# A change to a kernel

A Trainium2 kernel in raw Bass. Each change is traced through the code before it is run; then its result is given, and at the end why.

## The inputs

From the reference program:

~~~python
D_MODEL = 1024
BATCH = 1
SEQ = 1024
DEPTH = 1
CHUNK = 64
Q_BLOCK = 128
A_HEADS = 8
A_HEAD_DIM = 64
B_Q_HEADS = 16
B_KV_HEADS = 2
B_GROUP = B_Q_HEADS // B_KV_HEADS
B_HEAD_DIM = 64
WINDOW = 128
WINDOW_CHUNKS = WINDOW // CHUNK
NUM_BUCKETS = 32
MAX_DISTANCE = 128
TOTAL_HEADS = A_HEADS + B_Q_HEADS
D_FF = 4 * D_MODEL
DEEPNORM_ALPHA = (2 * DEPTH) ** 0.25
DEEPNORM_BETA = (8 * DEPTH) ** -0.25
LN_EPS = 1e-5
NEG_INF = -1e30
A_QK_WIDTH = A_HEADS * 2 * A_HEAD_DIM
A_V_WIDTH = A_HEADS * 2 * A_HEAD_DIM
B_Q_WIDTH = B_Q_HEADS * B_HEAD_DIM
B_KV_WIDTH = B_KV_HEADS * B_HEAD_DIM
IN_WIDTH = 2 * A_QK_WIDTH + A_V_WIDTH + B_Q_WIDTH + 2 * B_KV_WIDTH + 2 * D_MODEL
kernel_name = 'hybrid_diffattn_swa_sink_gated_deepnorm'
_drawn_inputs = setup_inputs
def setup_inputs(seed: int = 0) -> dict:
    key = jax.random.key(seed)
    ks = jax.random.split(key, 24)
    nrm = jax.random.normal
    f_in = D_MODEL ** -0.5
    col_scale = jnp.concatenate([
        jnp.ones((2 * A_QK_WIDTH,)), jnp.full((A_V_WIDTH,), DEEPNORM_BETA),
        jnp.ones((B_Q_WIDTH + B_KV_WIDTH,)), jnp.full((B_KV_WIDTH,), DEEPNORM_BETA),
        jnp.ones((2 * D_MODEL,))]) * f_in
    return {
        'x': nrm(ks[0], (BATCH, SEQ, D_MODEL)),
        'ln_in_g': 1.0 + 0.02 * nrm(ks[1], (D_MODEL,)),
        'ln_in_b': 0.02 * nrm(ks[2], (D_MODEL,)),
        'rel_bias': 0.5 * nrm(ks[3], (NUM_BUCKETS, TOTAL_HEADS)),
        'w_in': nrm(ks[4], (DEPTH, D_MODEL, IN_WIDTH)) * col_scale,
        'lambda_q1': 0.1 * nrm(ks[5], (DEPTH, A_HEAD_DIM)),
        'lambda_k1': 0.1 * nrm(ks[6], (DEPTH, A_HEAD_DIM)),
        'lambda_q2': 0.1 * nrm(ks[7], (DEPTH, A_HEAD_DIM)),
        'lambda_k2': 0.1 * nrm(ks[8], (DEPTH, A_HEAD_DIM)),
        'subln_g': 1.0 + 0.02 * nrm(ks[9], (DEPTH, 2 * A_HEAD_DIM)),
        'sinks': 0.5 * nrm(ks[10], (DEPTH, B_Q_HEADS)),
        'w_branch_a': nrm(ks[11], (DEPTH, A_V_WIDTH, D_MODEL)) * (DEEPNORM_BETA * A_V_WIDTH ** -0.5),
        'w_branch_b': nrm(ks[12], (DEPTH, B_Q_WIDTH, D_MODEL)) * (DEEPNORM_BETA * B_Q_WIDTH ** -0.5),
        'w_out': nrm(ks[13], (DEPTH, D_MODEL, D_MODEL)) * (DEEPNORM_BETA * f_in),
        'ln1_g': 1.0 + 0.02 * nrm(ks[14], (DEPTH, D_MODEL)),
        'ln1_b': 0.02 * nrm(ks[15], (DEPTH, D_MODEL)),
        'w_ff1': nrm(ks[16], (DEPTH, D_MODEL, D_FF)) * (DEEPNORM_BETA * f_in),
        'w_ff2': nrm(ks[17], (DEPTH, D_FF, D_MODEL)) * (DEEPNORM_BETA * D_FF ** -0.5),
        'ln2_g': 1.0 + 0.02 * nrm(ks[18], (DEPTH, D_MODEL)),
        'ln2_b': 0.02 * nrm(ks[19], (DEPTH, D_MODEL)),
    }
def setup_inputs(seed=0):
    import zlib
    import numpy as np
    out = dict(_drawn_inputs(seed))
    spreads = {}
    factors = {'lambda_q1': 200.0,
     'lambda_k1': 5.041,
     'lambda_q2': 7.362,
     'lambda_k2': 8.0,
     'subln_g': 26.971,
     'sinks': 200.0,
     'w_branch_b': 14.882,
     'ln1_g': 7.881,
     'ln1_b': 7.885,
     'ln2_g': 24.738,
     'ln2_b': 24.024}
    for name, (base, spread) in spreads.items():
        noise = np.random.default_rng([zlib.crc32(name.encode()), seed]).standard_normal(out[name].shape)
        drawn = base * np.exp(spread * noise) if base else spread * noise
        out[name] = __import__('jax').numpy.asarray(drawn.astype(out[name].dtype))
    for name, factor in factors.items():
        out[name] = (out[name] * factor).astype(out[name].dtype)
    return out
~~~

## The kernel

This version passes the check below. Parts that the changes do not touch are left out, as marked.

~~~python
import math
from contextlib import ExitStack
import numpy as np
import concourse.bass as bass
from concourse import mybir
F32 = mybir.dt.float32
F32R = mybir.dt.float32r
ALU = mybir.AluOpType
ACT = mybir.ActivationFunctionType
P = 128
SEQ = 1024
DM = 1024
KT = DM // P
NT = SEQ // P
HALF = 512
CHUNK = 64
HD = 64
A_HEADS = 8
# ... lines 19 to 23 left out
ALPHA = 2.0 ** 0.25
# ... lines 25 to 27 left out
SCALE = HD ** -0.5
LINE = 384
NEAR = 255
Q_A, K_A, V_A, Q_B, K_B, V_B, G_A, G_B = 0, 1024, 2048, 3072, 4096, 4224, 4352, 5376
TILES = ([(k, h) for h in range(A_HEADS) for k in ("qa", "ka", "va")]
# ... lines 33 to 35 left out
TILE = {t: n for n, t in enumerate(TILES)}
# ... lines 37 to 42 left out
ORDER = [(0, 0), (1, 0), (0, 1), (1, 1)]
# ... lines 44 to 50 left out
POS = {o: g for g, o in enumerate(ORDER)}
LAST = [max(POS[(_n, 0)], POS[(_n, 1)]) for _n in range(len(TILES))]
B_GROUP = POS[(TILE[("qb", 0)], 1)]
def freed(kind_by_act, group):
    return sum((TILES[ORDER[g][0]][0] in FREED_BY_ACT) == kind_by_act for g in range(group + 1))
def count_of(kinds, group):
    return sum(TILES[ORDER[g][0]][0] in kinds for g in range(group + 1))
MLP_FREED = freed(False, 2 * FF0 - 1)
BATCHES = []
for _h in range(A_HEADS):
    for _i in range(NT):
        if _i > 0:
            BATCHES += [("pa", _h, _i - 1, b) for b in range(1 + (_i - 1) // 4)]
        elif _h > 0:
# ... lines 65 to 72 left out
SCORES = [("a", h, i, m, c) for h in range(A_HEADS) for i in range(NT) for c in range(1 + i // 4) for m in range(2)]
SCORES += [("b", s // NT, s % NT, m, 0) for s in range(B_STEPS) for m in range(2)]
SCORE = {s: n for n, s in enumerate(SCORES)}
# ... lines 76 to 84 left out
U_TAIL = {(n, half): b for b, (n, half) in zip((0, 1, 2, 3, 4, 5, 6, 11), [(n + t, half) for n in (0, 2) for t, half in FF_ORDER])}
W2_TAIL = [7, 12, 9, 14]
def program(nc, x, ln_in_g, ln_in_b, rel_bias, w_in, lambda_q1, lambda_k1, lambda_q2, lambda_k2, subln_g, sinks,
            w_branch_a, w_branch_b, w_out, ln1_g, ln1_b, w_ff1, w_ff2, ln2_g, ln2_b, bucket_onehot, identity, out):
    x_spill = nc.dram_tensor("x_spill", (SEQ, DM), F32, kind="Internal").ap()
    o_spill = nc.dram_tensor("o_spill", (SEQ, DM), F32, kind="Internal").ap()
    mix_spill = nc.dram_tensor("mix_spill", (KT, P, SEQ), F32, kind="Internal").ap()
    bias_line = nc.dram_tensor("bias_line", (A_HEADS + B_HEADS, LINE), F32, kind="Internal").ap()
    bias_rows = nc.dram_tensor("bias_rows", (A_HEADS + B_HEADS, P, LINE), F32, kind="Internal").ap()
    with ExitStack() as ctx:
        def sb(name, shape, dt=F32):
            return ctx.enter_context(nc.sbuf_tensor(name, shape, dt))
        def sem(name):
            return ctx.enter_context(nc.semaphore(name))
        y_at = -(-nc.sbuf_base // 32) * 32
        y = [sb("y_hi", [P, KT, SEQ], F32R), sb("y_lo", [P, KT, SEQ], F32R)]
        aux = [nc.alloc_sbuf_tensor_at(f"aux{i}", [P, 2, SEQ], F32, offset=y_at + (i * KT + 6) * SEQ * 4) for i in range(2)]
        hT = [sb("hT_hi", [P, KT, SEQ], F32R), sb("hT_lo", [P, KT, SEQ], F32R)]
        p_more = nc.alloc_sbuf_tensor_at("p_more", [P, 2, SEQ], F32R, offset=y_at + 4 * KT * SEQ * 4)
        res = sb("res", [P, NT, DM])
        mix = sb("mix", [P, 4, SEQ])
        w_raw = sb("w_raw", [P, KT, P])
        w = [sb("w_hi", [P, 2, KT, P], F32R), sb("w_lo", [P, 2, KT, P], F32R)]
        o_buf = sb("o_buf", [P, DM])
        bias_b_buf = sb("bias_b_buf", [P, DM])
        bias_b = [t[:, 0:768].rearrange("p (j m k) -> p j m k", j=2, m=2) for t in (bias_b_buf, o_buf)]
# ... lines 111 to 118 stand in the diff
        pT = [[t.rearrange("p (t q) -> p t q", q=P) for t in (s[:, r, :] for r in range(2))] for s in (y[1][:, 4:6, :], p_more)]
        pT_b = [[t[:, slot, 0:768] for t in y] for slot in (3, 6)]
        q_b = [t[:, 0:2, :].rearrange("p h (j q) -> p h j q", j=2) for t in y]
        s_b = mix[:, 0:2, :].rearrange("p s k -> p (s k)")[:, 0:1568].rearrange("p (s c k) -> p s c k", s=2, c=4)
        p_b = mix[:, 2:4, 0:768]
# ... lines 124 to 136 left out
        lam_rows = mix[:, 3, 600:600 + 4 * HD].rearrange("p (n d) -> p n d", n=4)
        ln_late = [o_buf[:, :], bias_b_buf[:, :]]
        y_full = [nc.alloc_sbuf_tensor_at(f"y_full{i}", [P, KT, SEQ], F32, offset=y_at + i * KT * SEQ * 4) for i in range(2)]
        (u, w2), (u_full, w2_full) = (
            [[t[:, :, :].rearrange("p s k -> p (s k)")[:, at:at + PRODUCTS * HALF].rearrange("p (s q) -> p s q", s=PRODUCTS) for t in pair]
             for at in (0, PRODUCTS * HALF)] for pair in (y, y_full))
        u_full, w2_full = u_full[1], w2_full[1]
        y_block, y_block_full = ([t[:, :, :].rearrange("p s (h q) -> p (s h) q", h=2) for t in pair] for pair in (y, y_full))
        first_sum = [t[:, 7, :].rearrange("p (t c) -> p t c", t=2) for t in y_full]
        sums_of = [[first_sum[t // 2][:, t % 2, :] for t in range(QUARTER)],
                   [mix[:, 2 + t // 2, t % 2 * HALF:(t % 2 + 1) * HALF] for t in range(QUARTER)],
                   [res[:, 4 + t, HALF:DM] for t in range(QUARTER)],
                   [res[:, 4 + t, 0:HALF] for t in range(QUARTER)],
                   [mix[:, t // 2, t % 2 * HALF:(t % 2 + 1) * HALF] for t in range(QUARTER)],
                   [res[:, t, 0:HALF] for t in range(QUARTER)],
                   [res[:, t, HALF:DM] for t in range(QUARTER)]]
# ... lines 153 to 170 left out
        banks = [ctx.enter_context(nc.psum_tensor(f"bank{i}", [P, HALF], F32)) for i in range(8)]
        GEMM, SC, TR, PV = banks[0:2], banks[2:5], banks[5:7], banks[7]
        RING = [banks[2], banks[3], banks[4], banks[7]]
# ... lines 174 to 189 left out
        raw_loaded = sem("raw_loaded")
        w_hi_done = sem("w_hi_done")
        w_lo_done = sem("w_lo_done")
        gemm_done = sem("gemm_done")
# ... lines 194 to 199 stand in the diff
        scores_done = sem("scores_done")
        scores_read = sem("scores_read")
        max_ready = sem("max_ready")
        exp_done = sem("exp_done")
# ... lines 204 to 220 left out
        spilled = sem("spilled")
# ... lines 222 to 263 left out
        def w_source(kind, n):
            cols = {"qa": Q_A, "ka": K_A, "va": V_A, "kb": K_B, "vb": V_B, "ga": G_A, "gb": G_B}
            if kind == "qb":
                src = w_in[0].rearrange("(t p) c -> p t c", p=P)
# ... lines 268 to 273 left out
            if kind in cols:
                src = w_in[0, :, cols[kind] + n * P:cols[kind] + (n + 1) * P]
            elif kind == "ma":
                src = w_branch_a[0, :, n * P:(n + 1) * P]
            else:
                src = w_ff1[0, :, n * P:(n + 1) * P]
            src = src.rearrange("(t p) c -> p t c", p=P)
# ... lines 281 to 284 left out
        def probs_tiles(batch):
# ... lines 286 to 297 left out
            src = vT
            return [(n, src[:, (4 * batch[2] + n) * P:(4 * batch[2] + n + 1) * P]) for n in range(4)]
        def batch_views(batch, part):
            kind, n = batch[0], BATCH[batch]
            bank = TR[n % 2][:, :].rearrange("p (n q) -> p n q", q=P)
# ... lines 303 to 306 left out
            if kind == "pb":
                _, s, b = batch
                width = 512 if b == 0 else 256
                return [(pT_b[s % 2][part][:, 512 * b:512 * b + width], TR[n % 2][:, 0:width])]
            if kind == "va":
                b = batch[2]
                return [(v_a[:, 4 * b:4 * b + 4, part, :], bank[:, :, :])]
            if kind == "vb":
                tiles = slice(4 * batch[2], 4 * batch[2] + 4)
                return ([(v_main[part].rearrange("p t (g e) -> p t g e", e=HD)[:, tiles, 0:3:2, :], bank.rearrange("p t (g e) -> p t g e", g=2))]
                        + [(v_side[part][g * HD:(g + 1) * HD, tiles, g * HD:(g + 1) * HD], bank[CHUNK:P, :, g * HD:(g + 1) * HD]) for g in range(2)])
            _, t, b = batch
            dst = hT if kind == "h1" else y
            return [(dst[part][:, 4 * b:4 * b + 4, t * P:(t + 1) * P], bank[:, :, :])]
        @block.sync
        def _(sp):
            def load_weights(n):
                if n >= 1:
                    sp.wait_ge(w_lo_done, n)
                for dst, src in w_source(*TILES[n]):
                    sp.dma_start(dst, src).then_inc(raw_loaded, 16)
            def constants(signal, *pairs):
                for dst, src in pairs:
                    sp.dma_start(dst, src).then_inc(signal, 16)
# ... lines 331 to 333 left out
            for t in range(NT):
                sp.dma_start(res[:, t, :], x[0, t * P:(t + 1) * P, :]).then_inc(x_loaded[t], 16)
# ... lines 336 to 352 left out
            def load_bias_a(h):
                if h >= 2:
                    sp.wait_ge(scores_read, SCORE[("a", h - 1, 0, 0, 0)])
                sp.dma_start(bias_a[:, h % 2, SEQ - 2 * P:SEQ], skewed(h, -P, 2 * P)).then_inc(bias_loaded[h % 2], 16)
            def load_residual(t):
                sp.wait_ge(merged_lo, 2 * (t + 1))
                sp.dma_start(res[:, t, :], x_spill[t * P:(t + 1) * P, :]).then_inc(res_loaded[t], 16)
            def load_bias_b(g):
                if g == 1:
                    sp.wait_ge(sq_done, A_HEADS * NT)
                    for slot in range(4):
                        sp.wait_ge(o_stored[slot], 16 * A_HEADS * NT // 4)
                if g >= 2:
                    sp.wait_ge(scores_read, SCORE[("b", g - 1, 0, 0, 0)])
# ... lines 367 to 375 stand in the diff
                    for t in range(NT):
                        sp.wait_ge(ln_done, t + 1)
                        sp.dma_start(x_spill[t * P:(t + 1) * P, :], res[:, t, :]).then_inc(spilled, 16)
                if n in (3, 4):
                    repeat_lines(n - 2)
                if kind == "qa" and i >= 1:
# ... lines 382 to 388 left out
                if n >= 3 and TILES[n - 3][0] == "mb":
                    c = TILES[n - 3][1]
                    sp.wait_ge(freed_dve, freed(False, 2 * (n - 3) + 1))
# ... lines 392 to 395 left out
                    sp.dma_start(res[:, c, :], o_spill[c * P:(c + 1) * P, :]).then_inc(o_loaded[c], 16)
# ... lines 397 to 405 left out
                if kind == "ma" and i == 0:
                    sp.wait_ge(scores_read, SCORE[("b", B_STEPS // NT - 1, NT - 1, 1, 0)] + 1)
# ... lines 408 to 427 left out
            def load_w2(s, row):
# ... lines 429 to 433 left out
                src = ff2[:, bass.ds(at if isinstance(s, int) else sp.snap(at), 1), :]
                sp.dma_start(w2_full[:, 5 * row:5 * row + 2, :], src.rearrange("p n (h c) -> p (n h) c", h=2)).then_inc(w2_loaded[row], 16)
# ... lines 436 to 470 left out
            for t in range(NT):
                sp.wait_ge(ln_done, 2 * NT + t + 1)
                sp.dma_start(out[0, TAIL[t] * P:(TAIL[t] + 1) * P, :], res[:, TAIL[t], :]).then_inc(stored, 16)
            sp.wait_ge(stored, 16 * NT)
            sp.wait_ge(spilled, 16 * NT)
# ... lines 476 to 479 left out
        def _(pe):
            def three(bank, lhs, rhs, start, stop):
                pe.matmul(bank, lhs[0], rhs[0], start=start, stop=False)
                pe.matmul(bank, lhs[0], rhs[1], start=False, stop=False)
                return pe.matmul(bank, lhs[1], rhs[0], start=False, stop=stop)
            def group(n, half, kts=range(KT)):
                g = POS[(n, half)]
                if kts[0] == 0:
                    pe.wait_ge(w_lo_done, n + 1)
                    if g >= 2:
                        act = TILES[ORDER[g - 2][0]][0] in FREED_BY_ACT
                        pe.wait_ge(freed_act if act else freed_dve, freed(act, g - 2))
                right = y if TILES[n][0] in ("ma", "mb") else hT
                for t in kts:
                    mm = three(GEMM[g % 2][:, :], [a[:, n % 2, t, :] for a in w],
                               [a[:, t, half * HALF:(half + 1) * HALF] for a in right], t == 0, t == KT - 1)
                    if n == FF0 - 1 and half == 1 and t < KT - 1:
                        mm.then_inc(y_freed, 1)
                if kts[-1] == KT - 1:
                    mm.then_inc(gemm_done, 1)
            def transposes(batch):
                n = BATCH[batch]
                if n >= 2:
                    pe.wait_ge(tr_lo, n - 1)
# ... lines 504 to 510 stand in the diff
                    for left, right in ((0, 0), (0, 1), (1, 0)):
# ... lines 512 to 518 stand in the diff
            pe.transpose(PV[:, 0:2 * KT], gb_rows, ident[0:2 * KT, 0:2 * KT]).then_inc(gb_turned, 1)
            def turn_tokens(n):
                half, kt = n // KT, n % KT
                if n >= 2:
                    pe.wait_ge(h_full_done, n - 1)
                for t in range(4):
                    if kt == 0:
                        pe.wait_ge(ln_done, 4 * half + t + 1)
                    mm = pe.transpose(TR[n % 2][:, t * P:(t + 1) * P], res[:, 4 * half + t, kt * P:(kt + 1) * P], ident[:, :])
                mm.then_inc(h_turned, 1)
# ... lines 529 to 531 left out
            pe.matmul(SC[0][0:A_HEADS + B_HEADS, 0:LINE], table, onehot, start=True, stop=True).then_inc(line_done, 1)
# ... lines 533 to 547 left out
            def attend_a(h, i):
# ... lines 549 to 552 left out
                for t in range(i + 1):
                    pe.matmul(PV[:, 0:2 * P], pT[i % 2][0][:, t, :], v_a[:, t, :, :], start=t == 0, stop=False)
                    mm = pe.matmul(PV[:, 0:P], pT[i % 2][1][:, t, :], v_a[:, t, 0, :], start=False, stop=t == i)
                mm.then_inc(pv_done, 1)
            for h in range(A_HEADS):
                at = 0
# ... lines 559 to 567 stand in the diff
                        group(*ORDER[6 * (h + 1) + at // 2], range(at % 2 * 4, at % 2 * 4 + 4))
                        at += 1
                        if piece == 0:
                            if i >= 4:
                                block_a(1)
# ... lines 573 to 578 left out
                            if i == 1:
                                pe.wait_ge(freed_act, freed(True, LAST[TILE[("va", h)]]))
                                for b in range(2):
                                    transposes(("va", h, b))
            def group_b(piece):
                group(*ORDER[B_GROUP + piece // 2], range(piece % 2 * 4, piece % 2 * 4 + 4))
            def scores_b(s):
                g, i = s // NT, s % NT
# ... lines 587 to 593 stand in the diff
                pe.wait_ge(pb_scaled, s + 1)
                for b in range(2 if s % NT else 1):
                    transposes(("pb", s, b))
            def attend_b(s):
                i = s % NT
# ... lines 599 to 607 left out
                for n, v in enumerate(values):
                    mm = three(PV[:, 0:2 * P], v, [t[:, n * 2 * P:(n + 1) * 2 * P] for t in pT_b[s % 2]], n == 0, n == len(values) - 1)
                mm.then_inc(pv_done, 1)
            for s in range(B_STEPS):
# ... lines 612 to 621 left out
                if s == 1:
                    group_b(1)
                    attend_a(A_HEADS - 1, NT - 1)
                    pe.wait_ge(freed_act, freed(True, LAST[TILE[("vb", 0)]]))
# ... lines 626 to 632 left out
            group(TILE[("gb", 1)], 0)
            transposes_b(B_STEPS - 1)
            attend_b(B_STEPS - 2)
            group(TILE[("gb", 1)], 1)
            attend_b(B_STEPS - 1)
            for kind in ("b", "a"):
                for c in range(KT):
# ... lines 640 to 643 left out
                    for half in range(2):
                        if kind == "a" or c >= 2:
                            group(TILE[("g" + kind, c)], half)
# ... lines 647 to 650 left out
                for c in range(KT):
                    for half in range(2):
                        group(TILE[("m" + kind, c)], half)
            for at, n in enumerate(WO_ORDER):
                pe.wait_ge(merged_lo, 2 * n + 2)
                pe.wait_ge(*wo_split(n))
                for g in range(4):
                    t, half = g // 2, g % 2
                    mm = three(RING[g][:, :], [a[:, n, t * P:(t + 1) * P] for a in hT],
# ... lines 660 to 667 left out
            for t in range(2, NT):
                for half in range(2):
                    pe.wait_ge(ring_read, ring - 3)
                    for n in range(KT):
                        mm = three(RING[ring % 4][:, :], [a[:, n, t * P:(t + 1) * P] for a in hT],
# ... lines 673 to 678 left out
            def hidden(s, k, kts=range(KT)):
# ... lines 680 to 682 left out
                pe.wait_ge(freed_dve, s * 4 + (MLP_FREED + k - 1))
                if k < 2 and not (isinstance(s, int) and s in (0, FF_STEPS - 1)):
                    pe.wait_ge(ring_read, s * PER_STEP + (RING0 - 5 + k))
                for t in kts:
                    mm = three(GEMM[k % 2][:, :], [a[:, n, t, :] for a in w],
                               [a[:, t, half * HALF:(half + 1) * HALF] for a in hT], t == 0, t == KT - 1)
                if kts[-1] == KT - 1:
                    mm.then_inc(gemm_done, 1)
            def result(s):
                for i in range(PRODUCTS):
                    pe.wait_ge(w2_lo, s * PRODUCTS + (i + 1))
                    pe.wait_ge(u_lo, s * PRODUCTS + (i + 1))
                    for t in range(QUARTER):
                        j = i * QUARTER + t
                        if j in (6, 7):
                            pe.wait_ge(freed_dve, s * 4 + (MLP_FREED + j - 3))
# ... lines 699 to 701 left out
            def last_result():
                pe.wait_ge(w2_lo, FAST * PRODUCTS + 8)
                for g in range(2 * NT):
# ... lines 705 to 708 left out
                    for n in range(4):
                        mm = three(RING8[g % 6][:, :], [a[:, U_TAIL[n, t // 4], t % 4 * P:(t % 4 + 1) * P] for a in y_block],
                                   [a[:, W2_TAIL[n] + half, :] for a in y_block], n == 0, n == 3)
                    mm.then_inc(ring_done, 1)
# ... lines 713 to 729 left out
        def _(act):
            splits = [0]
            def split_weights(upto):
                while splits[0] <= min(upto, len(TILES) - 1):
# ... lines 734 to 737 left out
                    act.activation(w[0][:, n % 2], w_raw[:, :, :], ACT.Copy).then_inc(w_hi_done, 1)
                    splits[0] += 1
            def batch_hi(batch, scale=1.0):
                act.wait_ge(tr_done, BATCH[batch] + 1)
                for dst, src in batch_views(batch, 0):
                    ins = act.activation(dst, src, ACT.Copy, scale=scale)
                ins.then_inc(tr_hi, 1)
            def group_hi(n, half):
                kind, h = TILES[n]
                g = POS[(n, half)]
# ... lines 748 to 759 stand in the diff
                    act.activation(res[:, h, cols], src, ACT.Sigmoid).then_inc(freed_act, 1)
            def deviation(n):
                act.wait_ge(var_ready, n + 1)
                act.activation(std[:, n % 4:n % 4 + 1], mean_var[:, 2 * (n % 4) + 1:2 * (n % 4) + 2], ACT.Sqrt, bias=eps).then_inc(std_done, 1)
            def normed(t):
                s = t % 4
                act.wait_ge(rstd_ready, t + 1)
                act.activation(res[:, t, :], res[:, t, :], ACT.Identity, bias=neg_mean[:, s:s + 1], scale=rstd[:, s:s + 1]).then_inc(ln_done, 1)
            def tokens_hi(n):
                act.wait_ge(h_full_done, n + 1)
                act.activation(hT[0][:, n % KT, n // KT * HALF:(n // KT + 1) * HALF], h_full[:, n % 4, :], ACT.Copy).then_inc(h_hi, 1)
            def deviation_late(n, t, scratch):
                act.wait_ge(mean_ready, n - NT + 1)
                act.activation(scratch, res[:, t, :], ACT.Square, bias=neg_mean[:, n % 4:n % 4 + 1],
                               accum_out=mean_var[:, 2 * (n % 4) + 1:2 * (n % 4) + 2]).then_inc(sq_done, 1)
                act.wait_ge(sq_done, A_HEADS * NT + n - NT + 1)
                act.activation(std[:, n % 4:n % 4 + 1], mean_var[:, 2 * (n % 4) + 1:2 * (n % 4) + 2], ACT.Sqrt, bias=eps, scale=1.0 / DM).then_inc(std_done, 1)
# ... lines 777 to 786 left out
            for n in range(KT):
# ... lines 788 to 791 left out
                if n == 3:
                    act.wait_ge(line_done, 1)
                    act.activation(line_sb, SC[0][0:A_HEADS + B_HEADS, 0:LINE], ACT.Copy).then_inc(line_sb_done, 1)
# ... lines 795 to 814 left out
            def out_rows(n, h, i):
# ... lines 816 to 819 left out
                act.activation(o_rows[:, n % 4, :], o_sum[:, n % 2, 0:P], ACT.Copy, scale=inv[:, i % 4, 0:1]).then_inc(o_scaled, 1)
# ... lines 821 to 917 left out
            for kind in ("b", "a"):
# ... lines 919 to 940 left out
                for c in range(KT):
                    split_weights(TILE[("m" + kind, c)] + 1)
                    if kind == "a":
                        for half in range(2):
# ... lines 945 to 948 left out
                            cols = slice(half * HALF, (half + 1) * HALF)
# ... lines 950 to 966 left out
            def w2_high(slot):
                act.activation(w2[0][:, slot, :], w2_full[:, slot, :], ACT.Copy).then_inc(w2_hi, 1)
            def u_high(slot):
                act.activation(u[0][:, slot, :], u_full[:, slot, :], ACT.Copy).then_inc(u_hi, 1)
# ... lines 971 to 993 left out
            def w2_tail_high(n):
                act.wait_ge(w2_loaded[n % 2], 16 * (FAST + 1 + n // 2))
                for b in (W2_TAIL[n], W2_TAIL[n] + 1):
                    act.activation(y_block[0][:, b, :], y_block_full[1][:, b, :], ACT.Copy).then_inc(w2_hi, 1)
            def u_tail_high(piece):
                b = U_TAIL[piece // 4 * 2 + FF_ORDER[piece % 4][0], FF_ORDER[piece % 4][1]]
                hidden_cut(FAST, piece, y_block_full[1][:, b, :])
                act.wait_ge(freed_dve, MLP_FREED + 4 * FAST + piece + 1)
                act.activation(y_block[0][:, b, :], y_block_full[1][:, b, :], ACT.Copy).then_inc(u_hi, 1)
# ... lines 1003 to 1018 left out
        def _(pool):
            splits = [0]
            def split_weights(upto):
                while splits[0] <= min(upto, len(TILES) - 1):
                    n = splits[0]
                    pool.wait_ge(w_hi_done, n + 1)
                    for at in range(0, KT, 2):
                        ins = pool.tensor_tensor(w[1][:, n % 2, at:at + 2], w_raw[:, at:at + 2, :], w[0][:, n % 2, at:at + 2].bitcast(F32), ALU.subtract)
                    ins.then_inc(w_lo_done, 1)
                    splits[0] += 1
            def bias_a_rest(h):
                slot = h % 2
                pool.wait_ge(bias_loaded[slot], 16 * (h // 2 + 1))
                pool.tensor_copy(bias_a[:, slot, 0:SEQ - 2 * P], bias_a[:, slot, SEQ - 2 * P:SEQ - 2 * P + 1].broadcast_to([P, SEQ - 2 * P])).then_inc(bias_ready, 1)
            pool.memset(eps, EPS).then_inc(eps_ready, 1)
            split_weights(0)
            for n in range(2 * KT):
                kt, cols = n % KT, slice(n // KT * HALF, (n // KT + 1) * HALF)
                pool.wait_ge(h_hi, n + 1)
                for at in range(0, HALF, HALF // 2):
                    half_cols = slice(cols.start + at, cols.start + at + HALF // 2)
                    ins = pool.tensor_tensor(hT[1][:, kt, half_cols], h_full[:, n % 4, at:at + HALF // 2], hT[0][:, kt, half_cols].bitcast(F32), ALU.subtract)
                ins.then_inc(h_lo, 1)
            splits[0] = 2
            for n in range(2, TILE[("qb", 1)] + 1):
                split_weights(n)
                kind, i = TILES[n]
                if kind == "qa" and i >= 1 or n == 2:
                    bias_a_rest(i)
            def set_sink(s):
                pool.tensor_copy(s_b[:, s % 2, :, 192:193], sink_b[:, s // NT, :].unsqueeze(2)).then_inc(sink_set, 1)
            pool.wait_ge(tr_done, BATCH[("pa", A_HEADS - 1, NT - 2, 1)] + 1)
            set_sink(0)
            set_sink(1)
            pool.wait_ge(scores_read, SCORE[("b", 0, 0, 0, 0)])
            for part in range(2):
                pool.memset(v_side[part].bitcast(F32), 0.0).then_inc(v_zero, 1)
            for s in range(B_STEPS):
# ... lines 1057 to 1062 left out
                if s % NT:
                    pool.tensor_tensor(p_b[:, slot, HALF:768].rearrange("p (c k) -> p c k", c=4), s_b[:, slot, :, 0:CHUNK],
                                       inv4[:, slot, :].unsqueeze(2).broadcast_to([P, 4, CHUNK]), ALU.mult)
                pool.tensor_tensor(p_b[:, slot, 0:HALF].rearrange("p (c k) -> p c k", c=4), s_b[:, slot, :, CHUNK:192],
                                   inv4[:, slot, :].unsqueeze(2).broadcast_to([P, 4, P]), ALU.mult).then_inc(pb_scaled, 1)
                if s == 0:
                    pool.wait_ge(pv_done, A_HEADS * NT)
                    for part in range(2):
                        pool.memset(v_main[part][:, :, HD:P].bitcast(F32), 0.0).then_inc(v_zero, 1)
                if s + 2 < B_STEPS:
                    set_sink(s + 2)
                if s % NT in (1, 3):
                    split_weights(TILE[("qb", 0)] + s // NT * 2 + s % NT // 2 + 2)
            for n in range(TILE[("gb", 2)], TILE[("ff", 0)] + 1):
                split_weights(n)
            for n in WO_POOL:
                pool.wait_ge(wo_hi, WO_ORDER.index(n) + 1)
                for at in range(0, DM, HALF):
                    ins = pool.tensor_tensor(y[1][:, n, at:at + HALF], mix[:, n % 4, at:at + HALF], y[0][:, n, at:at + HALF].bitcast(F32), ALU.subtract)
                ins.then_inc(wo_lo[0], 1)
            pool.wait_ge(ln_in_scaled, 2)
            for t in range(ROWS_DVE, NT):
                pool.wait_ge(res_loaded[t], 16)
                for at in range(0, DM, HALF):
                    ins = pool.tensor_tensor(res[:, t, at:at + HALF], res[:, t, at:at + HALF], ln_in[0][:, at:at + HALF], ALU.mult)
                ins.then_inc(h_gained[1], 1)
                pool.wait_ge(h_gained[1], t - ROWS_DVE + 1)
                for at in range(0, DM, HALF):
                    ins = pool.tensor_tensor(res[:, t, at:at + HALF], res[:, t, at:at + HALF], ln_in[1][:, at:at + HALF], ALU.add)
                ins.then_inc(h_rows[1], 1)
            def ff1_lo(s, n):
                pool.wait_ge(w_hi_done, s * 2 + (FF0 + n + 1))
                pool.tensor_tensor(w[1][:, n % 2], w_raw[:, :, :], w[0][:, n % 2].bitcast(F32), ALU.subtract).then_inc(w_lo_done, 1)
            def w2_low(s, n, slot):
                pool.wait_ge(w2_hi, s * PRODUCTS + (n + 1))
                pool.tensor_tensor(w2[1][:, slot, :], w2_full[:, slot, :], w2[0][:, slot, :].bitcast(F32), ALU.subtract).then_inc(w2_lo, 1)
            def u_low(s, n, slot):
                pool.wait_ge(u_hi, s * PRODUCTS + (n + 1))
                pool.tensor_tensor(u[1][:, slot, :], u_full[:, slot, :], u[0][:, slot, :].bitcast(F32), ALU.subtract).then_inc(u_lo, 1)
# ... lines 1102 to 1114 left out
            def tail_low(done, n, b, signal):
                pool.wait_ge(done, FAST * PRODUCTS + n + 1)
                pool.tensor_tensor(y_block[1][:, b, :], y_block_full[1][:, b, :], y_block[0][:, b, :].bitcast(F32), ALU.subtract).then_inc(signal, 1)
# ... lines 1118 to 1136 left out
        def _(dve):
            ticks = [0]
            def link(ins):
                ticks[0] += 1
                ins.then_inc(dve_chain, 1)
                dve.wait_ge(dve_chain, ticks[0])
            def batch_lo(batch, scale=None):
                dve.wait_ge(tr_hi, BATCH[batch] + 1)
                for (dst, src), (hi, _) in zip(batch_views(batch, 1), batch_views(batch, 0)):
                    if scale is None:
                        ins = dve.tensor_tensor(dst, src, hi.bitcast(F32), ALU.subtract)
                    else:
                        ins = dve.scalar_tensor_tensor(dst, src, scale, hi.bitcast(F32), ALU.mult, ALU.subtract)
                ins.then_inc(tr_lo, 1)
            def qk_lo(n, half):
                kind, h = TILES[n]
                g = POS[(n, half)]
# ... lines 1154 to 1163 stand in the diff
                    ins = dve.bn_stats(stats[:, 6 * half:6 * half + 6], res[:, t, half * HALF:(half + 1) * HALF])
                link(ins)
                link(dve.bn_aggr(mean_var[:, 2 * s:2 * s + 2], stats))
                dve.tensor_scalar(neg_mean[:, s:s + 1], mean_var[:, 2 * s:2 * s + 1], -1.0, None, ALU.mult).then_inc(var_ready, 1)
            def scales(t):
# ... lines 1169 to 1172 left out
                dve.tensor_tensor(neg_mean[:, s:s + 1], neg_mean[:, s:s + 1], rstd[:, s:s + 1], ALU.mult).then_inc(rstd_ready, 1)
            def tokens_full(n):
# ... lines 1175 to 1178 left out
                dve.tensor_scalar(h_full[:, n % 4, :], TR[n % 2][:, :], gb_cols[:, kt:kt + 1], gb_cols[:, KT + kt:KT + kt + 1],
                                  ALU.mult, ALU.add).then_inc(h_full_done, 1)
            def centre_row(n, t, gain, dst):
                s = n % 4
                link(dve.tensor_tensor(stats[:, 2:3], stats[:, 0:1], stats[:, 1:2], ALU.add))
                dve.tensor_scalar(neg_mean[:, s:s + 1], stats[:, 2:3], -1.0 / DM, None, ALU.mult).then_inc(mean_ready, 1)
                dve.wait_ge(mean_ready, n - NT + 1)
                dve.scalar_tensor_tensor(dst, res[:, t, :], neg_mean[:, s:s + 1], gain, ALU.add, ALU.mult).then_inc(ln_gain, 1)
            def finish_row(n, t, src, shift):
# ... lines 1188 to 1191 left out
                dve.scalar_tensor_tensor(res[:, t, :], src, rstd[:, s:s + 1], shift, ALU.mult, ALU.add).then_inc(ln_done, 1)
            def row_and_sum(t, half, bank):
                cols = slice(half * HALF, (half + 1) * HALF)
                dve.tensor_tensor_reduce(out=res[:, t, cols], in0=res[:, t, cols], in1=bank, scale=1.0, scalar=0.0,
# ... lines 1196 to 1214 left out
            dve.tensor_tensor(w[1][:, 1], w_raw[:, :, :], w[0][:, 1].bitcast(F32), ALU.subtract).then_inc(w_lo_done, 1)
# ... lines 1216 to 1221 left out
            for m in range(2):
                ins = dve.tensor_tensor(lam_rows[:, 2 * m, :], lam_rows[:, 2 * m, :], lam_rows[:, 2 * m + 1, :], ALU.mult)
            link(ins)
            for m in range(2):
                ins = dve.reduce_sum(lam_e[:, m:m + 1], lam_rows[:, 2 * m, :], mybir.AxisListType.X)
            ins.then_inc(lam_dve, 1)
# ... lines 1228 to 1253 left out
            for h in range(A_HEADS):
# ... lines 1255 to 1257 left out
                for i in range(NT):
# ... lines 1259 to 1264 left out
                    for c in range(chunks):
                        for m in range(2):
                            lo, hi = c * HALF, min((c + 1) * HALF, (i + 1) * P)
# ... lines 1268 to 1303 left out
            for s in range(B_STEPS):
# ... lines 1305 to 1312 left out
                for m in range(2):
                    n = SCORE[("b", g, i, m, 0)]
                    dve.wait_ge(scores_done, n + 1)
                    for j in range(2):
                        c = 2 * j + m
                        ins = dve.tensor_tensor_reduce(out=s_b[:, slot, c, first:192], in0=SC[n % 3][:, j * 192 + first:(j + 1) * 192],
# ... lines 1319 to 1342 left out
            def gated(kind, c, half, dst):
                g = POS[(TILE[(kind, c)], half)]
                cols = slice(half * HALF, (half + 1) * HALF)
                dve.wait_ge(gemm_done, g + 1)
                dve.tensor_tensor(dst[:, c % 4 if dst is mix else c, cols], GEMM[g % 2][:, :], res[:, c, cols], ALU.mult).then_inc(freed_dve, 1)
            def merged_low(n):
                c, cols = n // 2, slice(n % 2 * HALF, (n % 2 + 1) * HALF)
                dve.wait_ge(merged_hi, n + 1)
                dve.tensor_tensor(hT[1][:, c, cols], res[:, c, cols], hT[0][:, c, cols].bitcast(F32), ALU.subtract).then_inc(merged_lo, 1)
            def over_norms(c):
                dve.wait_ge(o_loaded[c], 16)
                for h in range(A_HEADS):
                    z = res[:, c, h * P:(h + 1) * P]
                    ins = dve.tensor_scalar(z, z, sq_sum[:, c, h:h + 1], None, ALU.mult)
# ... lines 1357 to 1388 left out
            for c in range(KT):
# ... lines 1390 to 1394 left out
                for half in range(2):
                    cols = slice(half * HALF, (half + 1) * HALF)
# ... lines 1397 to 1435 left out
            def dve_step(s):
# ... lines 1437 to 1460 left out
                for j in range(PER_STEP):
                    i, total = j // QUARTER, sums_of[j // QUARTER][j % QUARTER]
                    dve.wait_ge(ring_done, s * PER_STEP + (RING0 + j + 1))
                    bank = RING8[j % 8][:, :]
                    if not isinstance(s, int):
                        ins = dve.tensor_tensor(total, total, bank, ALU.add)
                    elif i in (0, 1, 4):
                        ins = dve.tensor_copy(total, bank)
                    else:
                        ins = dve.scalar_tensor_tensor(total, total, ALPHA, bank, ALU.mult, ALU.add)
# ... lines 1471 to 1479 left out
            left, right, low_left, low_right = ([res[:, at + 2 * n:at + 2 * n + 2, cols] for n in range(2)]
# ... lines 1481 to 1524 left out
    half, exact = BUCKETS // 2, BUCKETS // 4
# ... lines 1526 to 1546 left out
~~~

## The check

Each version is built for the chip and then run in the instruction-level simulator with its race detector on. The run must end, and the outputs must be finite and agree with the reference within bounds. A version can fail by a data race, a semaphore race, a deadlock, NaN or inf, wrong values, a read of memory that it has not written, or a refusal by the build. The simulator fills memory that was never written with NaN and refuses most reads of bytes that still belong to an earlier tile.

## Change 1, to the kernel above

~~~diff
--- before.py
+++ after.py
@@ -111,8 +111,11 @@
         ident = sb("ident", [P, P])
         small = sb("small", [P, 260])
         unused = sb("unused", [P, P])
-        q = [t[:, 0:2, :] for t in y]
-        k = [t[:, 2:4, :] for t in y]
+        k_b = [t[:, 2, :] for t in y]
+        q_a = [t[:, 0:2, :] for t in y]
+        HI_ROWS, LO_ROWS = ((slice(0, HD), slice(HD, P)), (slice(HD, P), slice(0, HD)))
+        k_odd = [nc.alloc_sbuf_tensor_at(f"k_odd{i}", [P, 2, SEQ], F32R, offset=y_at + (4 * KT + 2 + 2 * i) * SEQ * 4) for i in range(2)]
+        k_a = [[[t[:, 2 + m, :] for t in y] for m in range(2)], [[t[:, m, :] for t in k_odd] for m in range(2)]]
         v_a = y[0][:, 4:6, :].rearrange("p s (t r e) -> p (s t) r e", r=2, e=P)
         v_main = [t[:, 4:6, :].rearrange("p s k -> p (s k)")[:, 0:NT * 192].rearrange("p (t c) -> p t c", t=NT) for t in y]
         v_side = [t[:, 7, :].rearrange("p (t c) -> p t c", t=NT) for t in y]
@@ -194,6 +197,7 @@
         freed_act = sem("freed_act")
         freed_dve = sem("freed_dve")
         qk_hi = sem("qk_hi")
+        k_doubled = [sem("k_doubled_left"), sem("k_doubled_right")]
         tr_done = sem("tr_done")
         tr_hi = sem("tr_hi")
         tr_lo = sem("tr_lo")
@@ -367,9 +371,26 @@
                 for j in range(2):
                     for m in range(2):
                         sp.dma_start(bias_b[g % 2][:, j, m, :], skewed(A_HEADS + 2 * g + j + 8 * m, -CHUNK, 192)).then_inc(bias_b_loaded[g % 2], 16)
+            def double_keys(h, half):
+                g = POS[(TILE[("ka", h)], half)]
+                cols = slice(half * HALF, (half + 1) * HALF)
+                sp.wait_ge(freed_dve, freed(False, g))
+                for m in range(2):
+                    for part in range(2):
+                        t = res[:, 2 + 2 * part + m, :] if h % 2 else y_full[part][:, 2 + m, :]
+                        sp.dma_start(t[LO_ROWS[m], cols], t[HI_ROWS[m], cols]).then_inc(k_doubled[half], 16)
             for n in range(2, FF0):
                 kind, i = TILES[n]
                 load_weights(n)
+                if n == 3:
+                    for half in range(2):
+                        double_keys(0, half)
+                if kind == "qa" and 2 <= i:
+                    for half in range(2):
+                        double_keys(i - 1, half)
+                if n == TILE[("kb", 0)]:
+                    for half in range(2):
+                        double_keys(A_HEADS - 1, half)
                 if n == 2:
                     sp.wait_ge(rows_dram[0], 16)
                     load_bias_a(0)
@@ -504,7 +525,7 @@
                 for at, src in probs_tiles(batch):
                     mm = pe.transpose(TR[n % 2][:, at * P:(at + 1) * P], src, ident[:, :])
                 mm.then_inc(tr_done, 1)
-            def scores(units, k_slot, pieces):
+            def scores(units, pieces):
                 if units[1] >= 3:
                     pe.wait_ge(scores_read, units[1] - 2)
                 for queries, keys, at in pieces:
@@ -512,7 +533,7 @@
                         for m in range(2):
                             rows = slice(m * HD, (m + 1) * HD)
                             mm = pe.matmul(SC[units[m] % 3][:, at:at + keys.stop - keys.start], queries[left][rows],
-                                           k[right][rows, k_slot, keys], start=not (left or right), stop=left == 1)
+                                           k_b[right][rows, keys], start=not (left or right), stop=left == 1)
                             if left == 1 and at == pieces[-1][2]:
                                 mm.then_inc(scores_done, 1)
             pe.wait_ge(gb_loaded, 3 * 16)
@@ -559,9 +580,18 @@
                 for i in range(NT):
                     if i == 0:
                         pe.wait_ge(freed_dve, freed(False, LAST[TILE[("ka", h)]]))
+                    if i % 4 == 0:
+                        pe.wait_ge(k_doubled[i // 4], 64 * (h + 1))
                     def block_a(c):
-                        scores([SCORE[("a", h, i, m, c)] for m in range(2)], h % 2,
-                               [([t[:, h % 2, i * P:(i + 1) * P] for t in q], slice(c * HALF, min((c + 1) * HALF, (i + 1) * P)), 0)])
+                        keys = slice(c * HALF, min((c + 1) * HALF, (i + 1) * P))
+                        for m in range(2):
+                            unit = SCORE[("a", h, i, m, c)]
+                            if unit >= 3:
+                                pe.wait_ge(scores_read, unit - 2)
+                            for part in range(2):
+                                mm = pe.matmul(SC[unit % 3][:, 0:keys.stop - keys.start], q_a[m][:, h % 2, i * P:(i + 1) * P],
+                                               k_a[h % 2][m][part][:, keys], start=part == 0, stop=part == 1)
+                            mm.then_inc(scores_done, 1)
                     block_a(0)
                     step = h * NT + i
                     for piece in range(HALVES[i]):
@@ -587,7 +617,7 @@
                 half, at = i // 4, i % 4 * P
                 if i % 4 == 0:
                     pe.wait_ge(freed_dve, freed(False, POS[(TILE[("qb", 2 * g + 1)], half)]))
-                scores([SCORE[("b", g, i, m, 0)] for m in range(2)], 0,
+                scores([SCORE[("b", g, i, m, 0)] for m in range(2)],
                        [([t[:, half, j, at:at + P] for t in q_b], slice(i * P - CHUNK if i else 0, (i + 1) * P), j * 192 + (0 if i else CHUNK))
                         for j in range(2)])
             def transposes_b(s):
@@ -748,12 +778,15 @@
                 act.wait_ge(gemm_done, g + 1)
                 cols = slice(half * HALF, (half + 1) * HALF)
                 src = GEMM[g % 2][:, :]
-                if kind == "qa":
-                    act.activation(q[0][:, h % 2, cols], src, ACT.Copy, scale=SCALE).then_inc(qk_hi, 1)
+                if kind in ("qa", "ka"):
+                    for m in range(2):
+                        dst = q_a[m][:, h % 2, :] if kind == "qa" else k_a[h % 2][m][0]
+                        ins = act.activation(dst[HI_ROWS[m], cols], src[HI_ROWS[m]], ACT.Copy, scale=SCALE if kind == "qa" else 1.0)
+                    ins.then_inc(qk_hi, 1)
                 elif kind == "qb":
                     act.activation(q_b[0][:, half, h % 2, :], src, ACT.Copy, scale=SCALE).then_inc(qk_hi, 1)
-                elif kind in ("ka", "kb"):
-                    act.activation(k[0][:, h % 2, cols], src, ACT.Copy).then_inc(qk_hi, 1)
+                elif kind == "kb":
+                    act.activation(k_b[0][:, cols], src, ACT.Copy).then_inc(qk_hi, 1)
                 elif kind in ("va", "vb"):
                     act.activation(vT[:, cols], src, ACT.Copy).then_inc(freed_act, 1)
                 else:
@@ -1154,10 +1187,16 @@
                 dve.wait_ge(qk_hi, count_of(("qa", "ka", "kb", "qb"), g))
                 cols = slice(half * HALF, (half + 1) * HALF)
                 if kind == "qb":
-                    hi, lo = (t[:, half, h % 2, :] for t in q_b)
+                    pieces = [[t[:, half, h % 2, :] for t in q_b] + [GEMM[g % 2][:, :]]]
+                elif kind == "kb":
+                    pieces = [[t[:, cols] for t in k_b] + [GEMM[g % 2][:, :]]]
+                elif kind == "qa":
+                    pieces = [[q_a[m][rows, h % 2, cols] for rows in (HI_ROWS[m], LO_ROWS[m])] + [GEMM[g % 2][HI_ROWS[m], :]] for m in range(2)]
                 else:
-                    hi, lo = (t[:, h % 2, cols] for t in (q if kind == "qa" else k))
-                dve.scalar_tensor_tensor(lo, GEMM[g % 2][:, :], 1.0 if kind in ("ka", "kb") else SCALE, hi.bitcast(F32), ALU.mult, ALU.subtract).then_inc(freed_dve, 1)
+                    pieces = [[t[HI_ROWS[m], cols] for t in k_a[h % 2][m]] + [GEMM[g % 2][HI_ROWS[m], :]] for m in range(2)]
+                for hi, lo, src in pieces:
+                    ins = dve.scalar_tensor_tensor(lo, src, 1.0 if kind in ("ka", "kb") else SCALE, hi.bitcast(F32), ALU.mult, ALU.subtract)
+                ins.then_inc(freed_dve, 1)
             def moments(n, t):
                 s = n % 4
                 for half in range(2):
~~~

### Trace

**Step 1. The hunks in order.**
- Views: `q`, `k` become `k_b` (y slot 2), `q_a` (y slots 0:2), `k_a` (y slots 2, 3 for even heads, `k_odd` for odd heads), plus `HI_ROWS`, `LO_ROWS`.
- Semaphores: `k_doubled[0..1]`.
- SP: `double_keys` and three call sites, at n == 3, at `qa` with i >= 2, and at `kb`.
- PE `scores`: loses `k_slot`, reads `k_b`.
- PE head loop: waits on `k_doubled`; `block_a` issues two 128-row matmuls per unit into `SC[unit % 3]`.
- PE B scores: call without a slot.
- ACT `group_hi`: two half-partition copies for `qa`/`ka`.
- DVE `qk_lo`: a list of pieces, with `freed_dve` on the last.

**Step 2. Where does `k_odd` lie?** Each [P, KT, SEQ] tensor takes 32768 bytes per partition. `p_more` at `y_at + 4 * KT * SEQ * 4` is byte 131072 past `y_at`, just after y_hi, y_lo, hT_hi and hT_lo, so it is res slots 0 and 1. `k_odd[0]` starts at 34 * 4096, res slots 2:4, and `k_odd[1]` at 36 * 4096, slots 4:6. `k_a[1][m][part]` is `k_odd[part][:, m, :]`, or res slot 2 + 2*part + m. The DMA names `res[:, 2 + 2 * part + m, :]`, the same bytes. For even heads `y_full[part][:, 2 + m, :]` matches `y[part]` slot 2 + m. No new space is taken.

**Step 3. Is the product right?** `HI_ROWS` is (0:64, 64:128) and `LO_ROWS` the reverse. For m = 0, ACT writes the high query on rows 0:64 of y_hi, and DVE writes the low part on rows 64:128 of the same tensor. For m = 1 the high part is on rows 64:128 of y_lo and the low part on rows 0:64. Each key part is on `HI_ROWS[m]`, and the DMA copies it to `LO_ROWS[m]`. A 128-row contraction gives (q_hi + q_lo)·k_part, and the two parts sum to all four products. `start=part == 0` opens the bank and part 1 accumulates. The fourth product only adds precision. Scale is SCALE for `qa` and 1 for `ka` in both engines.

**Step 4. Are the operands legal?** The DVE low write reads PSUM and SBUF on the same rows but writes 64 partitions away for `qa`. The present `vb` path already moves `bank[CHUNK:P, ...]` to `v_side[part][0:HD]` on the same engines, so 64-row shifts build and have defined results there. There is one PSUM and one SBUF tensor input, so neither the two-PSUM nor the split-quadrant SBUF case arises. The DMA moves 64 partitions SBUF to SBUF, F32 to F32, with no cast. Matmul output is at most 512 fp32, one bank.

**Step 5. Doubling counts.** For one head and half there are 2 × 2 DMAs of 16, so 64. Calls: head 0 at n = 3, head 1 at n = 6 (i = 2), up to head 6 at i = 7, then head 7 at `kb`. PE waits 64*(h+1) at i = 0 on the first semaphore and at i = 4 on the second: 64 for head 0, 256 for head 3, 512 for head 7. All eight are supplied. Keys up to (i+1)*128 for i < 4 stay within the first 512 columns, so half 1 is needed only from i = 4.

**Step 6. Can head h+1's increments meet head h's wait?** For half 0 the `ka` group of h+1 is issued by PE after the i = 0 wait, and SP waits for its `freed_dve`, so no. For half 1 the question is whether group (ka(h+1), 1) precedes the wait at i = 4. `HALVES` and the later `ORDER` lines are left out. Every `HALVES[i]` from i = 4 must be at least 1 because piece 0 holds `block_a(1)`, and a head has 12 half-groups. With the first-head order, ka half 1 is the fourth group and would end in the eighth piece. It would be early only if eight pieces fell in i < 4. This stays unproved.

**Step 7. Does SP block?** At n = 3, `load_weights(3)` needs tile 2 split, then `double_keys(0)` waits for groups 1 and 3, which use tiles 0 and 1 and hT. The spills and `load_bias_a(0)` are at n = 2, so nothing needed comes later. At n = 3i the keys of head i-1 were produced during head i-2, before PE asks for them. `load_weights(3i)` needs va(i-1) split, whose slot is freed by qa(i-1), again in head i-2. The new call stands before the printed `if kind == "qa" and i >= 1` block, so any bias wait there comes later. For `kb`, a position at tile 24, 25 or 26 needs at most tile 23's groups, done in head 6. Its exact index is left out, but the groups that PE issues during head 7 begin at tile 24 and B scores need kb at once.

**Step 8. Reuse of key bytes.** Keys of h+2 overwrite those of h during head h+1. ACT writes after `gemm_done` of a group that PE issued after head h's scores. PE had already waited for both of head h's doublings, so the DMA reads and writes are done too. `double_keys(h+2)` follows `freed_dve` of that group. During head 7 `kb` writes y slot 2, last used by head 6; head 7 reads `k_odd`. `pT_b` in y slot 3 is also after head 6. `q_b` versus `q_a` uses the same slots as the old `q`. Gates gb 0 and 1 fill res 0 and 1; gates with c >= 2 begin only after `attend_b(B_STEPS - 1)`, past head 7.

**Step 9. Is res 2:6 free when ka(1) is written?** SP reads those rows into `x_spill`, signalling `spilled`. SP issues this before tile 3's weights, but the Trainium skill's DMA page says completion is not FIFO per issuing engine. `p_more` has the same hazard: ACT first writes it for pa(0, 1), batched in step i = 2, so an ordering wait must exist in the omitted ACT lines, and a shared count is safe only at 128. If ka(1) half 0 is not the first group of head 0 and pieces are spread thinly early, it is copied after that batch. The exact line is not printed, so this is the thinnest spot.

**Step 10. Bank reuse and signals.** Unit n reuses the bank of n - 3 and waits `scores_read` >= n - 2, exactly that unit's read. The old code waited for the pair; the new one waits per unit, and `scores_done` still rises once per unit in `SCORES` order. `qk_hi` and `freed_dve` each still rise once per group, on the last piece of an in-order queue, so `count_of` and `freed` hold.

**Step 11. Early use of y slot 3.** ka(0) with m = 1 now writes slot 3 before head 0, earlier than before. No printed alias puts setup data there: `aux` is slots 6:8. The omitted alias lines cannot be checked.

**Step 12. Weighing.** Layout, algebra, counts and cycles close. The riskiest new access is ACT's first write to `k_odd` against the spill reads, a possible data race resting on unseen order; the key doubling itself is closed by `pe.wait_ge(k_doubled[i // 4], 64 * (h + 1))`. No printed line shows a failure, so a pass is expected.

Verdict before the run: it passes the check (chance of passing: 75 in 100).

### Result

The version read memory that it had not written, or went out of bounds.

~~~text
RuntimeError: Attempt to read data for sbuf tensor y_full0_54 (id: 25) accessed memory that's potentially conflicting with
  - y_hi (line 96, 
~~~

## Trying a fix

The message, cut after "y_hi (line 96,", reports a read through sbuf tensor `y_full0_54`, id 25, of bytes conflicting with `y_hi`. `y_full[0]` is placed at `y_at`, over `y_hi`. For head 0, ACT writes the high keys through `k_a[0][m][0]`, a view of `y[0]`. Then `double_keys(0, half)` reads those bytes as `y_full[part][:, 2 + m, :]`, set off by its line `t = res[...] if h % 2 else y_full[part][...]`. Equal addresses do not make the read acceptable: the bytes belong to the tensor that wrote them. The `res` branch has the same slip, since odd heads' keys are written through `k_odd`. A repair must name the writing tensor on both sides of the DMA, as fp32, because an F32R destination counts as a cast, which SP cannot do. `k_a` with `bitcast(F32)` covers both branches.

~~~diff
--- before.py
+++ after.py
@@ -378,6 +378,6 @@
                 for m in range(2):
                     for part in range(2):
-                        t = res[:, 2 + 2 * part + m, :] if h % 2 else y_full[part][:, 2 + m, :]
-                        sp.dma_start(t[LO_ROWS[m], cols], t[HI_ROWS[m], cols]).then_inc(k_doubled[half], 16)
+                        t = k_a[h % 2][m][part]
+                        sp.dma_start(t[LO_ROWS[m], cols].bitcast(F32), t[HI_ROWS[m], cols].bitcast(F32)).then_inc(k_doubled[half], 16)
             for n in range(2, FF0):
                 kind, i = TILES[n]
~~~

Writers, the doubling DMA and the matmuls now all name `y` or `k_odd`, so each read finds bytes of its own tensor; addresses and counts are unchanged. `memset` already writes `v_side[part].bitcast(F32)`, so such a destination builds on another engine. The remaining risk is a fault that this stop hid: ACT's first write to `k_odd` against the `x_spill` reads, or the early increments of `k_doubled[1]`, both resting on left-out lines. A pass is the likelier outcome. Chance of passing: 77 in 100.

The patched version passed the check.

The run confirms that both branches build and pass under the writers' names; it was not on a chip. The odd-head branch was mended with the even one, so neither edit is proven alone. The DMAs, bytes, waits and counts are unchanged: the patch quiets the ownership check while the program does the same as before, and gives up no part of the change. The forecast's two further risks were guesses at left-out lines; the race detector reported neither.

## Why change 1 failed

The deciding rule is the check's own: most reads are refused where an overlapping tensor holds the data, whatever the order. Before the change, the keys were written and read under `k`, a view of `y`, and no copy stood between. Only the checker objects to this read: by the code's offsets both names mean the same 4-byte elements, and `freed_dve` comes after both key writes. The chip was not run.

The trace in hindsight. Step 2 was true about the bytes but stopped short: it treated equal addresses as closing the matter and never asked under which name the bytes had been written. The printed lines of `group_hi` and `double_keys` answer that, and the check's stated refusal of bytes belonging to an earlier tile made it a question to settle before the run.

Step 8 repeated the omission by checking only the time order of the DMA, and step 12's "No printed line shows a failure" was therefore false. So was its claim that the key doubling is closed by `pe.wait_ge(k_doubled[i // 4], 64 * (h + 1))`: that wait orders PE after the copy and says nothing about the copy's own read. Step 4 likewise passed the DMA on its shape and dtype without asking about the name.

Step 9's worry about the spill of `res`, and step 6's about early increments, are separate from the message. The patched version adds no wait for either and passed with the race detector on, so the simulator found no race there. The lines that order them are left out.

To carry over. When a change adds or renames an access over overlapping SBUF allocations, compare the tensor that last wrote the bytes with the tensor that each read names. For a copy this covers its own source read and every later read of its destination. Equal offsets and a correct semaphore wait do not satisfy this simulator's ownership check.
